# A change to a kernel

A Trainium2 kernel in raw Bass. Each change is traced through the code before it is run; then its result is given, and at the end why.

## The inputs

From the reference program:

~~~python
D_MODEL = 1024
BATCH = 1
SEQ = 512
DEPTH = 1
HEAD_DIM = 64
NA_HEADS = 8
NB_HEADS = 8
NB_KV_HEADS = 2
GRID_W = 64
NA_KH_MAX = 8
NA_KW = 16
WIN = 128
BLOCK = 128
ROPE_THETA = 10000.0
D_FF = 2816
EPS = 1e-6
WIDTH_A = NA_HEADS * HEAD_DIM
WIDTH_BQ = NB_HEADS * HEAD_DIM
WIDTH_BKV = NB_KV_HEADS * HEAD_DIM
D_IN = 3 * WIDTH_A + WIDTH_BQ + 2 * WIDTH_BKV + 2 * D_MODEL
SPLITS = (WIDTH_A, 2 * WIDTH_A, 3 * WIDTH_A,
          3 * WIDTH_A + WIDTH_BQ,
          3 * WIDTH_A + WIDTH_BQ + WIDTH_BKV,
          3 * WIDTH_A + WIDTH_BQ + 2 * WIDTH_BKV,
          3 * WIDTH_A + WIDTH_BQ + 2 * WIDTH_BKV + D_MODEL)
DEPTH_2 = 2
N_MIXERS = 2
CONV_K = 4
M_INNER = 2 * D_MODEL
M_HEADS = 4
M_DV = M_INNER // M_HEADS
M_DK = M_DV // 2
M_CHUNK = 64
R_WIDTH = 3 * D_MODEL // 2
R_BLOCKS = 8
R_BS = R_WIDTH // R_BLOCKS
LRU_C = 8.0
N_A = (DEPTH_2 + 1) // 2
N_B = DEPTH_2 // 2
_drawn_inputs = setup_inputs
def setup_inputs(seed=0):
    out = dict(first_inputs(seed))
    for name, value in second_inputs(seed + 1).items():
        if name != "x":
            out[name + "_2"] = value
    return out
def setup_inputs(seed=0):
    import zlib
    import numpy as np
    out = dict(_drawn_inputs(seed))
    spreads = {}
    factors = {'ffn1_norm': 3.975,
     'mix_norm': 8.0,
     'na_rpb': 5.038,
     'sink_logit': 8.0,
     'ffn2_norm': 4.755,
     'm_conv_b_2': 3.162,
     'm_b_i_2': 64.0,
     'm_skip_2': 3.59,
     'r_b_a_2': 55.734,
     'r_b_x_2': 29.102,
     'm_norm_w_2': 3.101}
    for name, (base, spread) in spreads.items():
        noise = np.random.default_rng([zlib.crc32(name.encode()), seed]).standard_normal(out[name].shape)
        drawn = base * np.exp(spread * noise) if base else spread * noise
        out[name] = __import__('jax').numpy.asarray(drawn.astype(out[name].dtype))
    for name, factor in factors.items():
        out[name] = (out[name] * factor).astype(out[name].dtype)
    return out
~~~

## The kernel

This version passes the check below. Parts that the changes do not touch are left out, as marked.

~~~python
import math
from contextlib import ExitStack, contextmanager
import concourse.bass as bass
from concourse import mybir
F32 = mybir.dt.float32
F32R = mybir.dt.float32r
ACT = mybir.ActivationFunctionType
ALU = mybir.AluOpType
AX_X = mybir.AxisListType.X
P = 128
T = 512
D = 1024
DC = D // P
UB = 8
F_CHUNKS = 22
HD = 64
# ... lines 17 to 19 left out
X_GROUPS = ((0, 1), (1, 2), (2, 4), (4, 6), (6, 8))
M_HEADS = 4
M_DV = 512
M_DK = 256
# ... lines 24 to 30 stand in the diff
U_MERGE = U_GATE + U_BRANCH
U_WOUT = DC
U_PAIR = 8
U_FFN1 = 0
U_MIX = U_FFN1 + U_FFN
# ... lines 36 to 38 left out
U_FFN2 = U_WOUT0 + U_WOUT
U_GATES = U_FFN2 + U_FFN
U_PAIR0 = U_GATES + 81
# ... lines 42 to 48 stand in the diff
G_BR0 = G_MERGE0 + U_GATE
G_WOUT0 = G_MERGE0 + 4 * DC
G_FFN2 = G_WOUT0 + DC
G_GATES = G_FFN2 + G_FFN
# ... lines 53 to 73 left out
V_FFN1, V_MIX, V_FFN2, V_FINAL, V_LN0, V_LN1, V_FINAL2 = (8 * k for k in range(7))
# ... lines 75 to 80 left out
V_ALL = V_PAIR + 4 * V_PER_PAIR
GATE_BLOCKS = [(0, 0), (1, 0), (0, 1), (1, 1), (2, 1), (1, 2), (2, 2)]
# ... lines 83 to 100 left out
def mlstm_evictions():
    order = [("G",)] + [("X", 0, c) for c in range(4)] + [("O", 0, 0)]
# ... lines 103 to 125 left out
class Lin:
    def __init__(self, c, m=0, i=None):
        self.c, self.m, self.i = c, m, i
    def __add__(self, k):
        return Lin(self.c + k, self.m, self.i)
    def v(self, scale=1):
        return self.c * scale if self.i is None else self.i * (self.m * scale) + self.c * scale
    def half(self):
        return Lin(self.c // 2, self.m // 2, self.i)
    @property
    def slot(self):
        assert self.m % 2 == 0
        return self.c % 2
class Steps:
    def __init__(self, engine, sem):
        self.engine, self.sem, self.at = engine, sem, Lin(0)
    def __call__(self, ins):
        ins.then_inc(self.sem, 1)
        self.at = self.at + 1
    def wait(self):
        self.engine.wait_ge(self.sem, self.at.v())
    @contextmanager
    def turns(self, i, n, per):
        start = self.at.c
        self.at = Lin(start, per, i)
# ... lines 151 to 157 stand in the diff
            return scope.enter_context(nc.sbuf_tensor(name, shape, dt))
        def sem(name):
            return ctx.enter_context(nc.semaphore(name))
        vecs = sb("vecs", [P, V_ALL])
# ... lines 162 to 167 left out
        rstd = sb("rstd", [P, T])
# ... lines 169 to 174 left out
        w_raw = sb("w_raw", [P, 2, UB * P])
        w_hi = sb("w_hi", [P, 2, UB * P], F32R)
        w_lo = sb("w_lo", [P, 2, UB * P], F32R)
# ... lines 178 to 191 stand in the diff
            yb_hi = sb("yb_hi", [P, 4, T], F32R, s)
# ... lines 193 to 276 left out
        bank = [banks[:, k, :] for k in range(8)]
# ... lines 278 to 290 left out
        unit_used = sem("unit_used")
# ... lines 292 to 303 left out
        gate_acted = sem("gate_acted")
# ... lines 305 to 310 stand in the diff
        branch_a_done = sem("branch_a_done")
# ... lines 312 to 401 left out
        tokens_squared = sem("tokens_squared")
# ... lines 403 to 408 stand in the diff
        N_PAIRS = len(PAIRS)
# ... lines 410 to 419 left out
        def load_x(engine, k):
            c0, c1 = X_GROUPS[k]
# ... lines 422 to 449 left out
        def _(pe):
            def product(o, pairs, n, last_of_unit=False, start=True, stop=True):
                ins = None
                for k, (b, hi, lo) in enumerate(pairs):
                    wh = w_hi[:, n.slot, b * P:(b + 1) * P]
                    wl = w_lo[:, n.slot, b * P:(b + 1) * P]
                    nc.tensor.matmul(o, wh, hi, start=start and k == 0, stop=False)
                    nc.tensor.matmul(o, wh, lo, start=False, stop=False)
                    ins = nc.tensor.matmul(o, wl, hi, start=False, stop=stop and k == len(pairs) - 1)
                if last_of_unit:
                    ins.then_inc(unit_used, 1)
                return ins
            def unit_ready(n):
                pe.wait_ge(lo_ready, (n + 1).v())
            def bank_free(g):
                pe.wait_ge(bank_read, (g + 1).v())
# ... lines 466 to 497 left out
            def first_units(n, g, nu, q):
                def chunk(e, k):
                    product(bank[HELD_BANKS[e]][:, :], [(k, u_hi[:, k, :], u_lo[:, k, :])], n + e, k == DC - 1,
                            start=k == 0, stop=k == DC - 1)
# ... lines 502 to 517 left out
            def norm_stat(q):
# ... lines 519 to 521 left out
                    nc.tensor.matmul(stat[:, :], ones[:, :], sumsq[:, :], start=True, stop=True).then_inc(stat_ready, 1)
                else:
# ... lines 524 to 549 stand in the diff
                for e in range(2):
                    linear8(Lin(U_MIX + e, 2, i), Lin(G_MIX + e, 2, i))
# ... lines 552 to 555 left out
            for part in range(4):
                n = Lin(U_MIX + 8 + part)
                unit_ready(n)
                for t in range(4):
                    tok = slice(t * P, (t + 1) * P)
                    for c in range(2):
                        k = 2 * part + c
                        wh, wl = w_hi[:, n.slot, c * T:(c + 1) * T], w_lo[:, n.slot, c * T:(c + 1) * T]
# ... lines 564 to 579 left out
            def pair_scores(t):
# ... lines 581 to 586 left out
                for e in range(2):
                    half = slice(HD * e, HD * (e + 1))
# ... lines 589 to 907 left out
                def chunk(k, c):
                    product(bank[RX_BANKS[k]][:, :], [(c, u_hi[:, c, :], u_lo[:, c, :])], Lin(U_PAIR0 + k), c == DC - 1,
                            start=c == 0, stop=c == DC - 1)
# ... lines 911 to 1006 left out
        def _(act):
            act.dma_start(vecs[:, 0:DC], vec_in[:, 0:DC]).then_inc(gains_loaded, 16)
            load_x(act, 0)
            def split_raw(n):
                act.wait_ge(raw_loaded[n.slot], (n.half() + 1).v(16))
                if n.i is not None or n.c >= 2:
                    act.wait_ge(unit_used, (n + (-1)).v())
                nc.scalar.activation(w_hi[:, n.slot, :], w_raw[:, n.slot, :], ACT.Copy).then_inc(hi_ready, 1)
# ... lines 1015 to 1028 left out
            def double_chunk(m):
                act.wait_ge(sq_added, 27 + m.v(2))
                nc.scalar.activation(at_chunk(u_hi, m), at_chunk(x, m), ACT.Copy, scale=gg[:, bass.ds(m.v(), 1)]).then_inc(u_hi_ready, 1)
                nc.scalar.activation(sq[:, m.slot:m.slot + 1, :], at_chunk(x, m), ACT.Square, scale=EPS ** 0.5).then_inc(sq_ready, 1)
                nc.scalar.activation(sqb[:, m.slot:m.slot + 1, :], at_chunk(x, m), ACT.Square,
                                     scale=vecs[:, bass.ds(m.v() + V_FINAL, 1)]).then_inc(sq_ready, 1)
            def ffn(f, q, q_next, nu_next, gcol, u0, g0):
                def gate_silu(i):
# ... lines 1037 to 1043 stand in the diff
                split_raw(Lin(u0 + 2))
                if f == 0:
# ... lines 1046 to 1059 left out
                if f == 0:
                    split_raw(Lin(u0 + 6))
                    gate_silu(1)
                    hid_high(1)
# ... lines 1064 to 1087 stand in the diff
                nc.scalar.activation(u_hi[:, m, :], x[:, m, :], ACT.Copy, scale=vecs[:, V_FFN1 + m:V_FFN1 + m + 1]).then_inc(u_hi_ready, 1)
            act.wait_ge(raw_loaded[0], 16)
            for half, ready in ((slice(0, 4 * P), first_hi), (slice(4 * P, 8 * P), hi_ready)):
                nc.scalar.activation(w_hi[:, 0, half], w_raw[:, 0, half], ACT.Copy).then_inc(ready, 1)
# ... lines 1092 to 1095 left out
            act.dma_start(vecs[:, DC:V_ALL], vec_in[:, DC:V_ALL]).then_inc(vec_loaded, 16)
# ... lines 1097 to 1122 left out
            def attended_hi(q):
                act.wait_ge(attended, 4 * q + 4)
                y = ya_hi if q < 4 else yb_hi
                if q < 4:
                    dst = y[:, q, :].rearrange("p (r j c) -> p j r c", j=4, r=8)
# ... lines 1128 to 1514 left out
        def _(dve):
# ... lines 1516 to 1525 left out
            def split_lo(n):
                dve.wait_ge(hi_ready, (n + 1).v())
                nc.vector.tensor_tensor(w_lo[:, n.slot, :], w_raw[:, n.slot, :], w_hi[:, n.slot, :].bitcast(F32), ALU.subtract)\
                  .then_inc(lo_ready, 1)
            def lo_part(dst, src, hi):
                return nc.vector.tensor_tensor(dst, src, hi.bitcast(F32), ALU.subtract)
            def unit_done(n):
                dve.wait_ge(unit_used, (n + 1).v())
            def scaled(dst, g, b=None):
                return nc.vector.tensor_tensor(dst, bank[g.slot if b is None else b][:, :], rstd[:, :], ALU.mult)
            def u_lo_chunk(nu, m, gcol, g=None):
# ... lines 1537 to 1539 left out
                nc.vector.scalar_tensor_tensor(at_chunk(u_lo, m), at_chunk(x, m), col, at_chunk(u_hi, m).bitcast(F32),
                                               ALU.mult, ALU.subtract).then_inc(u_lo_ready, 1)
            def sums_low(k):
                dve.wait_ge(sums_hi_ready, k)
                lo_part(sums_lo, sumsq[:, :], sums_hi).then_inc(sums_lo_ready, 1)
            def norm_rstd(q):
                dve.wait_ge(rms_ready, q + 1)
                nc.vector.reciprocal(rstd[:, :], rms[:, :]).then_inc(rstd_ready, 1)
                dve.wait_ge(rstd_ready, q + 1)
            def add_to_x(m, g, factor, b=None):
                nc.vector.scalar_tensor_tensor(at_chunk(x, m), bank[g.slot if b is None else b][:, :].unsqueeze(1), factor, at_chunk(x, m),
# ... lines 1551 to 1559 stand in the diff
                    scaled(gate[:, :], None, HELD_BANKS[2 * i]).then_inc(bank_read, 1)
                    if split is not None:
                        split_lo(Lin(u0 + split))
# ... lines 1563 to 1569 stand in the diff
                    activated(i)
                if f > 0:
                    sums_low(2)
                split_lo(Lin(u0 + 2))
# ... lines 1574 to 1580 left out
                if f == 0:
                    held(1, 6, gate_ahead=True)
                    split_lo(Lin(u0 + 7))
                    unit_done(Lin(u0 + 5))
# ... lines 1585 to 1612 stand in the diff
                    step.wait()
                    ins = nc.vector.scalar_tensor_tensor(dst, src[:, c, j:j + T], w(j), dst, ALU.mult, ALU.add)
# ... lines 1615 to 1667 left out
            def gate_scaled_at(u):
                unit_done(Lin(U_MERGE0 + u))
                dst = gate_a[:, u, :] if u < DC else gate_b[:, u - DC, :]
# ... lines 1671 to 2246 left out
        def _(pool):
            step = Steps(pool, pool_step)
            def norm_sum(q, chunks=DC):
# ... lines 2250 to 2252 left out
                for m in range(chunks):
# ... lines 2254 to 2261 stand in the diff
            pool.dma_start(mask_b[:, :], maskb_in).then_inc(tab_loaded, 16)
            for h in range(4):
                pool.dma_start(bias[:, h // 2, h % 2, :], bias_in[h]).then_inc(bias_loaded[h // 2], 16)
            pool.wait_ge(tab_loaded, 32)
            pool.wait_ge(rstd_ready, 2)
            for k in range(2):
                nc.gpsimd.tensor_tensor(rope[:, k, :], rope[:, k, :], rstd[:, :], ALU.mult).then_inc(rope_scaled, 1)
# ... lines 2269 to 2273 left out
            for h in range(4, 8):
# ... lines 2275 to 2281 stand in the diff
                for k, (total, part) in enumerate(((sumsq, sq), (sumsqb, sqb))):
                    pool.wait_ge(sq_ready, 24 + 2 * m + k + 1)
                    pool.wait_ge(sq_added, 27 + 2 + 2 * m + k)
                    nc.gpsimd.tensor_tensor(total[:, :], total[:, :], part[:, m % 2, :], ALU.add).then_inc(sq_added, 1)
            pool.wait_ge(stat_ready, 5)
            pool.dma_start(causal[:, :], causal_in).then_inc(causal_loaded, 16)
# ... lines 2288 to 2356 left out
def blocks(w, pairs):
    import numpy as np
    u = np.zeros((P, UB * P), np.float32)
    for k, (r, c) in enumerate(pairs):
        u[:, k * P:(k + 1) * P] = w[r * P:(r + 1) * P, c * P:(c + 1) * P]
    return u
def wide(w, r0):
    import numpy as np
    return np.concatenate([w[r0 * P:(r0 + 1) * P], w[(r0 + 1) * P:(r0 + 2) * P]], axis=1)
def weight_stream(a):
    import numpy as np
    units = []
# ... lines 2369 to 2380 stand in the diff
    for c in range(8):
        columns(w, c)
    for part in range(4):
# ... lines 2384 to 2416 left out
    for p in range(4):
# ... lines 2418 to 2420 left out
        for wg in (a["r_w_a_2"][0], a["r_w_x_2"][0]):
            pair = np.zeros((3 * P, 3 * P), np.float32)
# ... lines 2423 to 2425 left out
    for part in range(2):
        for c in range(DC):
            columns(a["r_w_out_2"][0], c, range(6 * part, 6 * part + 6))
    while len(units) < U_ALL:
# ... lines 2430 to 2435 stand in the diff
    def put(col, vec):
        v[:, col:col + len(vec) // P] = vec.reshape(-1, P).T
    for col, vec in ((V_FFN1, a["ffn1_norm"][0]), (V_MIX, a["mix_norm"][0]), (V_FFN2, a["ffn2_norm"][0]),
# ... lines 2439 to 2445 left out
        col, part = V_HEAD + h * V_PER_HEAD, slice(h * M_DV, (h + 1) * M_DV)
# ... lines 2447 to 2453 left out
        col, part = V_PAIR + p * V_PER_PAIR, slice(p * 3 * P, (p + 1) * 3 * P)
# ... lines 2455 to 2473 left out
def tables():
    import numpy as np
    half = HD // 2
# ... lines 2477 to 2483 left out
    return rope.astype(np.float32), mask, np.eye(P, dtype=np.float32), np.where(k >= q, 0, far).astype(np.float32)
def kernel(**inputs):
    import numpy as np
    import concourse.bacc as bacc
    from concourse.bass_utils import run_bass_kernel_spmd
    a = {k: np.asarray(v) for k, v in inputs.items()}
    rope, mask, ident, causal = tables()
# ... lines 2491 to 2496 stand in the diff
    }
# ... lines 2498 to 2503 left out
~~~

## The check

Each version is built for the chip and then run in the instruction-level simulator with its race detector on. The run must end, and the outputs must be finite and agree with the reference within bounds. A version can fail by a data race, a semaphore race, a deadlock, NaN or inf, wrong values, a read of memory that it has not written, or a refusal by the build. The simulator fills memory that was never written with NaN and refuses most reads of bytes that still belong to an earlier tile. The race detector takes semaphore waits and drains, with what follows from them, as order. Queue order serves between TensorE's matmuls and transposes, except in the row-tile case below; on another engine it does not order a compute instruction's write after an earlier compute instruction's read, whatever the distance. It also counts as data races, when nothing orders them, two engines on one PSUM bank and 32-partition quadrant, reads included; two matmuls from different row tiles of one tiling mode into one bank and quadrant; and two Pool instructions in which different Q7 cores both read or both write the same 16 partitions, the cores being counted from each operand's start partition. A wait on an engine's compute instruction covers its earlier compute instructions. Most reads of SBUF or PSUM bytes last written under another tensor's name are refused, padding included.

## Change 1, to the kernel above

~~~diff
--- before.py
+++ after.py
@@ -24,7 +24,10 @@
 RG_CHUNKS = 12
 KEY_COL0 = (0, 8, 24, 32)
 BIAS_OF = (0, 1, 1, 2)
-U_FFN = 2 * F_CHUNKS + 3 * DC
+F_PLAIN = 6
+N_SP = 8
+DOWN_PARTS = (range(0, F_PLAIN), range(F_PLAIN, 14), range(14, F_CHUNKS))
+U_FFN = 2 * F_PLAIN + 3 * DC
 U_QKV = 18
 U_GATE = 2 * DC
 U_BRANCH = DC
@@ -42,7 +45,7 @@
 U_ROUT = U_PAIR0 + 4 * U_PAIR
 U_END = U_ROUT + 2 * DC
 U_ALL = U_END
-G_FFN = 2 * F_CHUNKS + DC
+G_FFN = 2 * F_PLAIN + 3 * DC
 G_FFN1 = 0
 G_MIX = G_FFN1 + G_FFN
 G_MERGE0 = G_MIX + 14
@@ -151,7 +154,22 @@
         yield
         assert self.at.c - start == per, (self.at.c - start, per)
         self.at = Lin(start + n * per)
-def build_program(nc, x_in, w_in, vec_in, bias_in, rope_in, maskb_in, ident_in, causal_in, out):
+def sp_products():
+    seq = [(5, 0), (1, 0), (6, 0), (2, 0), (7, 0)]
+    for p in range(N_SP - 1):
+        seq += [(1, p + 1), (4, p), (5, p + 1), (6, p + 1), (3, p), (7, p + 1), (2, p + 1)]
+    return seq + [(4, N_SP - 1), (3, N_SP - 1)]
+SP_SEQ = sp_products()
+N_PROD = len(SP_SEQ)
+SP_AT = {kp: j for j, kp in enumerate(SP_SEQ)}
+SP_SLOT = [(j + 2) % 4 for j in range(N_PROD - 1)] + [2]
+SP_SLOT_FREE = [max([i for i in range(j) if SP_SLOT[i] == SP_SLOT[j]], default=None) for j in range(N_PROD)]
+SP_LAST_IN = [max(j for j in range(N_PROD) if SP_SLOT[j] == k) for k in range(2)]
+DOWN1_AFTER = SP_AT[1, 5]
+DOWN1_SLOT_FREE = [max(j for j in range(DOWN1_AFTER + 1) if SP_SLOT[j] == k) for k in range(2)]
+SP_BANKS = ((3, 4), (5, 6), (7, 2))
+H1, H2 = slice(0, T // 2), slice(T // 2, T)
+def build_program(nc, x_in, w_in, mat_in, vec_in, bias_in, rope_in, maskb_in, ident_in, causal_in, out):
     ctx = ExitStack()
     with ctx:
         def sb(name, shape, dt=F32, scope=ctx):
@@ -178,14 +196,34 @@
         u_hi = sb("u_hi", [P, DC, T], F32R)
         u_lo = sb("u_lo", [P, DC, T], F32R)
         with ExitStack() as s:
-            hid_hi = sb("hid_hi", [P, F_CHUNKS, T], F32R, s)
-            hid_lo = sb("hid_lo", [P, F_CHUNKS, T], F32R, s)
-            gate = sb("gate", [P, T], F32, s)
-            gate_act = sb("gate_act", [P, T], F32, s)
-            up = sb("up", [P, T], F32, s)
-            hid = sb("hid", [P, T], F32, s)
-            sqb = sb("sqb", [P, 2, T], F32, s)
-            sumsqb = sb("sumsqb", [P, T], F32, s)
+            hid_hi = sb("hid_hi", [P, 8, T], F32R, s)
+            hid_lo = sb("hid_lo", [P, 8, T], F32R, s)
+            m1 = sb("m1", [P, 2, UB * P], F32, s)
+            m2 = sb("m2", [P, UB * P], F32, s)
+            m3 = sb("m3", [P, UB * P], F32, s)
+            m4 = sb("m4", [P, UB * P], F32, s)
+            mx = sb("mx", [P, UB * P], F32, s)
+            xs_hi = sb("xs_hi", [P, 4, UB * P], F32R, s)
+            with ExitStack() as s2:
+                xs_lo = sb("xs_lo", [P, 4, UB * P], F32R, s2)
+            with ExitStack() as s2:
+                xs = sb("xs", [P, 4, UB * P], F32, s2)
+                with ExitStack() as s3:
+                    w_hi2 = sb("w_hi2", [P, 2, UB * P], F32R, s3)
+                    w_lo2 = sb("w_lo2", [P, 2, UB * P], F32R, s3)
+                with ExitStack() as s3:
+                    uf = sb("uf", [P, DC, T], F32, s3)
+                    with ExitStack() as s4:
+                        gate = sb("gate", [P, T], F32, s4)
+                        gate_act = sb("gate_act", [P, T], F32, s4)
+                        up = sb("up", [P, T], F32, s4)
+                        hid = sb("hid", [P, T], F32, s4)
+                        sqb = sb("sqb", [P, 2, T], F32, s4)
+                        sumsqb = sb("sumsqb", [P, T], F32, s4)
+                    with ExitStack() as s4:
+                        acc = sb("acc", [P, 2, 2, T], F32, s4)
+                        part3 = sb("part3", [P, 2, T], F32, s4)
+                        ga1 = sb("ga1", [P, T], F32, s4)
         with ExitStack() as s:
             ya_hi = sb("ya_hi", [P, 4, T], F32R, s)
             ya_lo = sb("ya_lo", [P, 4, T], F32R, s)
@@ -305,6 +343,21 @@
         hid_ready = sem("hid_ready")
         hid_hi_ready = sem("hid_hi_ready")
         hid_lo_ready = sem("hid_lo_ready")
+        m1_loaded = [sem("m1_loaded0"), sem("m1_loaded1")]
+        m2_loaded = sem("m2_loaded")
+        m3_loaded = sem("m3_loaded")
+        m4_loaded = sem("m4_loaded")
+        mx_ready = sem("mx_ready")
+        m_summed = sem("m_summed")
+        combo_hi = sem("combo_hi")
+        combo_lo = sem("combo_lo")
+        snapped = sem("snapped")
+        c_ready = sem("c_ready")
+        m_hi = sem("m_hi")
+        m_lo = sem("m_lo")
+        m_used = sem("m_used")
+        uf_ready = sem("uf_ready")
+        xs_sum = sem("xs_sum")
         rcol_ready = sem("rcol_ready")
         vb_turned = sem("vb_turned")
         vb_ready = sem("vb_ready")
@@ -403,6 +456,22 @@
         tokens_summed = sem("tokens_summed")
         stored = sem("stored")
         block = ctx.enter_context(nc.Block())
+        def slot_of(pair, pair2, j):
+            k = SP_SLOT[j]
+            return pair[:, k, :] if k < 2 else pair2[:, k - 2, :]
+        def product_source(k, p):
+            return (None, m1[:, p % 2, :], m2[:, :], m2[:, :], m4[:, :], mx[:, :], m1[:, p % 2, :], m3[:, :])[k]
+        def quarter(t, kh, half):
+            return t[:, 4 * kh:4 * kh + 4, half]
+        def combo(t, k):
+            return t[:, k, :].rearrange("p (k t) -> p k t", k=4)
+        def hids(f, p, k):
+            return PER_F * f + F_PLAIN + 2 * p + k
+        def pairs_split(f, p):
+            return (F_PLAIN + N_SP) * f + F_PLAIN + p + 1
+        PER_F = F_PLAIN + 2 * N_SP
+        QUARTERS = ((0, H1), (1, H1), (1, H2))
+        T1, T2, T3, T4 = range(4)
         def grid(ap, c0, n):
             return ap.rearrange("p (r c) -> p r c", r=8)[:, :, c0:c0 + n]
         PAIRS = [(kind, m, j) for kind in ("a", "b") for m in range(4) for j in range(4)]
@@ -524,26 +593,72 @@
                     pe.wait_ge(sums_lo_ready, min(q, 4))
                     nc.tensor.matmul(stat[:, :], ones_r[:, :], sums_hi, start=True, stop=False)
                     nc.tensor.matmul(stat[:, :], ones_r[:, :], sums_lo, start=False, stop=True).then_inc(stat_ready, 1)
+            def pair_product(f, j):
+                k, p = SP_SEQ[j]
+                q = N_SP * f + p
+                o = bank[SP_BANKS[{2: 1, 5: 2, 3: 2}.get(k, 0)][p % 2]]
+                pe.wait_ge(m_lo, N_PROD * f + j + 1)
+                if j == 0:
+                    pe.wait_ge(combo_lo, 7 * (f + 1))
+                if k == 1 and p >= 2:
+                    pe.wait_ge(gate_acted, hids(f, p - 2, 2))
+                if k == 2 and p >= 2:
+                    pe.wait_ge(c_ready, 3 * (q - 2) + 1)
+                if k == 3:
+                    pe.wait_ge(c_ready, 3 * q + 2)
+                if k == 4:
+                    pe.wait_ge(snapped, 3 * q + 3)
+                if k == 5 and p >= 2:
+                    pe.wait_ge(c_ready, 3 * (q - 2) + 3)
+                if k == 6:
+                    pe.wait_ge(snapped, 3 * q + 1)
+                if k == 7:
+                    pe.wait_ge(snapped, 3 * q + 2)
+                wh, wl = slot_of(w_hi, w_hi2, j), slot_of(w_lo, w_lo2, j)
+                fresh = k in (1, 2, 5)
+                for c in range(2):
+                    for kk in range(4):
+                        if k <= 3:
+                            kh, half = QUARTERS[k - 1]
+                            hi, lo = u_hi[:, 4 * kh + kk, half], u_lo[:, 4 * kh + kk, half]
+                        else:
+                            t = (T4, T1, T2, T3)[k - 4]
+                            hi, lo = xs_hi[:, t, kk * 256:(kk + 1) * 256], xs_lo[:, t, kk * 256:(kk + 1) * 256]
+                        b = slice((2 * kk + c) * P, (2 * kk + c + 1) * P)
+                        half_bank = o[:, c * 256:(c + 1) * 256]
+                        nc.tensor.matmul(half_bank, wh[:, b], hi, start=fresh and kk == 0, stop=False, skip_group_check=True)
+                        nc.tensor.matmul(half_bank, wh[:, b], lo, start=False, stop=False, skip_group_check=True)
+                        ins = nc.tensor.matmul(half_bank, wl[:, b], hi, start=False, stop=kk == 3, skip_group_check=True)
+                ins.then_inc(m_used, 1)
+            def down_columns(f, part, u0, g0):
+                chunks = DOWN_PARTS[part]
+                for m in range(DC):
+                    n, g = Lin(u0 + 2 * F_PLAIN + DC * part + m), Lin(g0 + 2 * F_PLAIN + DC * part + m)
+                    unit_ready(n)
+                    bank_free(g)
+                    for k in range(len(chunks)):
+                        if m == 0 and part == 0:
+                            pe.wait_ge(hid_lo_ready, (F_PLAIN + N_SP) * f + k + 1)
+                        if m == 0 and part > 0 and k % 2 == 0:
+                            pe.wait_ge(hid_lo_ready, pairs_split(f, 4 * (part - 1) + k // 2))
+                        product(bank[g.slot][:, :], [(k, hid_hi[:, k, :], hid_lo[:, k, :])], n, k == len(chunks) - 1,
+                                start=k == 0, stop=k == len(chunks) - 1)
             def ffn(f, q, nu, u0, g0):
                 if f == 0:
                     program_start()
                 else:
                     first_units(Lin(u0), Lin(g0), nu, q)
-                with pe.Fori(3 if f == 0 else 2, F_CHUNKS) as i:
+                with pe.Fori(3 if f == 0 else 2, F_PLAIN) as i:
                     n, g = Lin(u0, 2, i), Lin(g0, 2, i)
                     linear8(n, g)
                     linear8(n + 1, g + 1)
-                with pe.Fori(0, DC // 2) as i:
-                    for e in range(2):
-                        n, g = Lin(u0 + 2 * F_CHUNKS + 3 * e, 6, i), Lin(g0 + 2 * F_CHUNKS + e, 2, i)
-                        bank_free(g)
-                        for part in range(3):
-                            unit_ready(n + part)
-                            for k in range(8 * part, min(8 * part + 8, F_CHUNKS)):
-                                if e == 0 and (k % 8 == 0 or k >= F_CHUNKS - 3):
-                                    pe.wait_ge(hid_lo_ready, F_CHUNKS * f + (k + 1 if k >= F_CHUNKS - 3 else min(k + 8, F_CHUNKS - 3)))
-                                product(bank[g.slot][:, :], [(k - 8 * part, hid_hi[:, k, :], hid_lo[:, k, :])],
-                                        n + part, k % 8 == 7 or k == F_CHUNKS - 1, start=k == 0, stop=k == F_CHUNKS - 1)
+                down_columns(f, 0, u0, g0)
+                for j in range(DOWN1_AFTER + 1):
+                    pair_product(f, j)
+                down_columns(f, 1, u0, g0)
+                for j in range(DOWN1_AFTER + 1, N_PROD):
+                    pair_product(f, j)
+                down_columns(f, 2, u0, g0)
             ffn(0, 0, 0, U_FFN1, G_FFN1)
             first_units(Lin(U_MIX), Lin(G_MIX), 1, 1)
             with pe.Fori(2, 4) as i:
@@ -1037,7 +1152,7 @@
                     act.wait_ge(bank_read, g0 + 2 * i + 3)
                     nc.scalar.activation(gate_act[:, :], gate[:, :], ACT.Silu).then_inc(gate_acted, 1)
                 def hid_high(i):
-                    act.wait_ge(hid_ready, f * F_CHUNKS + i + 1)
+                    act.wait_ge(hid_ready, f * PER_F + i + 1)
                     nc.scalar.activation(hid_hi[:, i:i + 1, :], hid[:, :].unsqueeze(1), ACT.Copy).then_inc(hid_hi_ready, 1)
                 if f > 0:
                     sums_high(27)
@@ -1064,24 +1179,143 @@
                     gate_silu(2)
                     split_raw(Lin(u0 + 7))
                     hid_high(2)
-                with act.Fori(3 if f == 0 else 1, F_CHUNKS) as i:
+                with act.Fori(3 if f == 0 else 1, F_PLAIN) as i:
                     n, g = Lin(u0, 2, i), Lin(g0, 2, i)
                     split_raw(n + 2)
                     act.wait_ge(bank_read, (g + 3).v())
                     nc.scalar.activation(gate_act[:, :], gate[:, :], ACT.Silu).then_inc(gate_acted, 1)
                     split_raw(n + 3)
-                    act.wait_ge(hid_ready, Lin(f * F_CHUNKS + 1, 1, i).v())
+                    act.wait_ge(hid_ready, Lin(f * PER_F + 1, 1, i).v())
                     nc.scalar.activation(hid_hi[:, bass.ds(i, 1), :], hid[:, :].unsqueeze(1), ACT.Copy).then_inc(hid_hi_ready, 1)
+                pairs_high(f, u0)
                 with act.Fori(0, DC // 2) as i:
                     for e in range(2):
-                        n, g = Lin(u0 + 2 * F_CHUNKS + 3 * e, 6, i), Lin(g0 + 2 * F_CHUNKS + e, 2, i)
-                        for part in range(3):
-                            split_raw(n + part + 2)
+                        n, g = Lin(u0 + 2 * F_PLAIN + 2 * DC + e, 2, i), Lin(g0 + 2 * F_PLAIN + 2 * DC + e, 2, i)
+                        split_raw(n + 2)
                         act.wait_ge(bank_read, (g + 3).v())
                         if f == 0:
                             norm_chunk(q_next, Lin(e, 2, i), nu_next, gcol)
                         else:
                             double_chunk(Lin(e, 2, i))
+            def pairs_high(f, u0):
+                down = [u0 + 2 * F_PLAIN + DC * part for part in range(3)]
+                def mat_high(j):
+                    k, p = SP_SEQ[j]
+                    q = N_SP * f + p
+                    if k == 1:
+                        act.wait_ge(m1_loaded[p % 2], 16 * (q // 2 + 1))
+                    if k == 2:
+                        act.wait_ge(m2_loaded, 16 * (q + 1))
+                    if k == 3:
+                        act.wait_ge(m_summed, 3 * q + 3)
+                    if k == 4:
+                        act.wait_ge(m4_loaded, 16 * (q + 1))
+                    if k == 5:
+                        act.wait_ge(mx_ready, 32 * (q + 1))
+                    if k == 6:
+                        act.wait_ge(m_summed, 3 * q + 2)
+                    if k == 7:
+                        act.wait_ge(m_summed, 3 * q + 1)
+                    if j == 0:
+                        act.wait_ge(combo_lo, 7 * (f + 1))
+                    if SP_SLOT_FREE[j] is not None:
+                        act.wait_ge(m_used, N_PROD * f + SP_SLOT_FREE[j] + 1)
+                    if j in (2, 3):
+                        act.wait_ge(unit_used, down[0] + DC - 3 + j)
+                    if j in (DOWN1_AFTER + 1, DOWN1_AFTER + 2):
+                        act.wait_ge(unit_used, down[1] + DC - 2 + j - DOWN1_AFTER)
+                    nc.scalar.activation(slot_of(w_hi, w_hi2, j), product_source(k, p), ACT.Copy).then_inc(m_hi, 1)
+                def combo_high(k, order):
+                    act.wait_ge(xs_sum, 4 * f + order)
+                    nc.scalar.activation(xs_hi[:, k, :], xs[:, k, :], ACT.Copy).then_inc(combo_hi, 1)
+                def quarter_high(k):
+                    act.wait_ge(uf_ready, DC * (f + 1))
+                    act.wait_ge(unit_used, down[0])
+                    kh, half = QUARTERS[k]
+                    nc.scalar.activation(quarter(u_hi, kh, half), quarter(uf, kh, half), ACT.Copy).then_inc(combo_hi, 1)
+                def ran(k, p):
+                    act.wait_ge(m_used, N_PROD * f + SP_AT[k, p] + 1)
+                def snap_p1(p):
+                    ran(1, p)
+                    if p >= 2:
+                        act.wait_ge(hid_lo_ready, pairs_split(f, p - 2))
+                    nc.scalar.activation(acc[:, p % 2, 0, :], bank[SP_BANKS[0][p % 2]][:, :], ACT.Copy).then_inc(snapped, 1)
+                def snap_p6(p):
+                    ran(6, p)
+                    if p >= 2:
+                        act.wait_ge(hid_lo_ready, pairs_split(f, p - 2))
+                    nc.scalar.activation(acc[:, p % 2, 1, :], bank[SP_BANKS[0][p % 2]][:, :], ACT.Copy).then_inc(snapped, 1)
+                def snap_p7(p):
+                    ran(7, p)
+                    if p >= 2:
+                        act.wait_ge(hid_ready, hids(f, p - 2, 2))
+                    nc.scalar.activation(part3[:, p % 2, :], bank[SP_BANKS[0][p % 2]][:, :], ACT.Copy).then_inc(snapped, 1)
+                def silu_first(p):
+                    ran(4, p)
+                    if p >= 1:
+                        act.wait_ge(hid_ready, hids(f, p - 1, 1))
+                    nc.scalar.activation(ga1[:, :], bank[SP_BANKS[0][p % 2]][:, :], ACT.Silu).then_inc(gate_acted, 1)
+                def silu_second(p):
+                    act.wait_ge(c_ready, 3 * (N_SP * f + p) + 2)
+                    nc.scalar.activation(part3[:, p % 2, :], part3[:, p % 2, :], ACT.Silu).then_inc(gate_acted, 1)
+                def pair_high(p):
+                    c0 = 2 * (p % 4)
+                    act.wait_ge(hid_ready, hids(f, p, 2))
+                    nc.scalar.activation(hid_hi[:, c0:c0 + 2, :].rearrange("p c (h t) -> p h c t", h=2),
+                                         acc[:, p % 2, :, :].rearrange("p h (c t) -> p h c t", c=2), ACT.Copy).then_inc(hid_hi_ready, 1)
+                for m in range(DC - 2):
+                    split_raw(Lin(down[0] + 2 + m))
+                    if m < 4:
+                        combo_high((T1, T3, T2, T4)[m], m + 1)
+                    else:
+                        quarter_high(m - 4)
+                quarter_high(2)
+                for j in range(4):
+                    mat_high(j)
+                snap_p1(0)
+                mat_high(4)
+                for p in range(N_SP - 1):
+                    at = SP_AT[1, p + 1]
+                    snap_p6(p)
+                    mat_high(at)
+                    if at == DOWN1_AFTER:
+                        act.wait_ge(m_used, N_PROD * f + DOWN1_SLOT_FREE[0] + 1)
+                        split_raw(Lin(down[1]))
+                        snap_p7(p)
+                        pair_high(p - 1)
+                        act.wait_ge(m_used, N_PROD * f + DOWN1_SLOT_FREE[1] + 1)
+                        split_raw(Lin(down[1] + 1))
+                        snap_p1(p + 1)
+                        silu_second(p)
+                        for m in range(DC - 2):
+                            split_raw(Lin(down[1] + 2 + m))
+                    mat_high(at + 1)
+                    if at != DOWN1_AFTER:
+                        snap_p7(p)
+                        if p >= 1:
+                            pair_high(p - 1)
+                    mat_high(at + 2)
+                    mat_high(at + 3)
+                    if at != DOWN1_AFTER:
+                        snap_p1(p + 1)
+                        silu_second(p)
+                    mat_high(at + 4)
+                    silu_first(p)
+                    mat_high(at + 5)
+                    mat_high(at + 6)
+                p = N_SP - 1
+                snap_p6(p)
+                mat_high(N_PROD - 2)
+                snap_p7(p)
+                mat_high(N_PROD - 1)
+                pair_high(p - 1)
+                silu_second(p)
+                act.wait_ge(m_used, N_PROD * f + SP_LAST_IN[0] + 1)
+                split_raw(Lin(down[2]))
+                silu_first(p)
+                act.wait_ge(m_used, N_PROD * f + SP_LAST_IN[1] + 1)
+                split_raw(Lin(down[2] + 1))
+                pair_high(p)
             def start_high(m):
                 if m < 2 or m % 2 == 0:
                     act.wait_ge(x_loaded[m if m < 2 else m // 2 + 1], 16)
@@ -1551,9 +1785,9 @@
                                                ALU.mult, ALU.add).then_inc(bank_read, 1)
             def ffn(f, q, nu_next, gcol, u0, g0, g_next=None):
                 def activated(i):
-                    dve.wait_ge(gate_acted, f * F_CHUNKS + i + 1)
+                    dve.wait_ge(gate_acted, f * PER_F + i + 1)
                     nc.vector.tensor_tensor(hid[:, :], gate_act[:, :], up[:, :], ALU.mult).then_inc(hid_ready, 1)
-                    dve.wait_ge(hid_hi_ready, f * F_CHUNKS + i + 1)
+                    dve.wait_ge(hid_hi_ready, f * (F_PLAIN + N_SP) + i + 1)
                     lo_part(hid_lo[:, i:i + 1, :], hid[:, :].unsqueeze(1), hid_hi[:, i:i + 1, :]).then_inc(hid_lo_ready, 1)
                 def held(i, split, gate_ahead=False):
                     unit_done(Lin(u0 + 2 * i))
@@ -1563,7 +1797,7 @@
                     unit_done(Lin(u0 + 2 * i + 1))
                     scaled(up[:, :], None, HELD_BANKS[2 * i + 1]).then_inc(bank_read, 1)
                     if gate_ahead:
-                        dve.wait_ge(gate_acted, f * F_CHUNKS + i + 1)
+                        dve.wait_ge(gate_acted, f * PER_F + i + 1)
                         unit_done(Lin(u0 + 2 * i + 2))
                         scaled(gate[:, :], Lin(g0 + 2 * i + 2)).then_inc(bank_read, 1)
                     dve.wait_ge(bank_read, g0 + 2 * i + 4)
@@ -1585,28 +1819,170 @@
                     scaled(up[:, :], Lin(g0 + 5)).then_inc(bank_read, 1)
                     dve.wait_ge(bank_read, g0 + 8)
                     activated(2)
-                with dve.Fori(3 if f == 0 else 1, F_CHUNKS) as i:
-                    n, g = Lin(u0, 2, i), Lin(g0, 2, i)
+                def chunk(i, n, g):
                     split_lo(n + 2)
                     unit_done(n)
                     scaled(gate[:, :], g).then_inc(bank_read, 1)
                     split_lo(n + 3)
                     unit_done(n + 1)
                     scaled(up[:, :], g + 1).then_inc(bank_read, 1)
-                    dve.wait_ge(gate_acted, Lin(f * F_CHUNKS + 1, 1, i).v())
+                    acted = f * PER_F + i + 1 if n.i is None else Lin(f * PER_F + 1, 1, i).v()
+                    split = f * (F_PLAIN + N_SP) + i + 1 if n.i is None else Lin(f * (F_PLAIN + N_SP) + 1, 1, i).v()
+                    at = slice(i, i + 1) if n.i is None else bass.ds(i, 1)
+                    dve.wait_ge(gate_acted, acted)
                     dve.wait_ge(bank_read, (g + 4).v())
                     nc.vector.tensor_tensor(hid[:, :], gate_act[:, :], up[:, :], ALU.mult).then_inc(hid_ready, 1)
-                    dve.wait_ge(hid_hi_ready, Lin(f * F_CHUNKS + 1, 1, i).v())
-                    lo_part(hid_lo[:, bass.ds(i, 1), :], hid[:, :].unsqueeze(1), hid_hi[:, bass.ds(i, 1), :])\
-                        .then_inc(hid_lo_ready, 1)
+                    dve.wait_ge(hid_hi_ready, split)
+                    lo_part(hid_lo[:, at, :], hid[:, :].unsqueeze(1), hid_hi[:, at, :]).then_inc(hid_lo_ready, 1)
+                def full(m):
+                    nc.vector.scalar_tensor_tensor(uf[:, m, :], x[:, m, :], vecs[:, norm_col + m:norm_col + m + 1], rstd[:, :],
+                                                   ALU.mult, ALU.mult).then_inc(uf_ready, 1)
+                norm_col = V_FFN1 if f == 0 else V_FFN2
+                with dve.Fori(3 if f == 0 else 1, F_PLAIN - 2) as i:
+                    chunk(i, Lin(u0, 2, i), Lin(g0, 2, i))
+                for i in range(F_PLAIN - 2, F_PLAIN):
+                    for m in range(4):
+                        full(4 * (i - F_PLAIN + 2) + m)
+                    chunk(i, Lin(u0 + 2 * i), Lin(g0 + 2 * i))
+                pairs_low(f, u0, g0)
                 with dve.Fori(0, DC // 2) as i:
                     for e in range(2):
-                        n, g = Lin(u0 + 2 * F_CHUNKS + 3 * e, 6, i), Lin(g0 + 2 * F_CHUNKS + e, 2, i)
-                        for part in range(3):
-                            split_lo(n + part + 2)
-                        unit_done(n + 2)
+                        n, g = Lin(u0 + 2 * F_PLAIN + 2 * DC + e, 2, i), Lin(g0 + 2 * F_PLAIN + 2 * DC + e, 2, i)
+                        split_lo(n + 2)
+                        unit_done(n)
                         add_to_x(Lin(e, 2, i), g, 0.5)
                         u_lo_chunk(nu_next, Lin(e, 2, i), gcol, g_next)
+            def pairs_low(f, u0, g0):
+                down = [u0 + 2 * F_PLAIN + DC * part for part in range(3)]
+                g_down = [g0 + 2 * F_PLAIN + DC * part for part in range(3)]
+                def mat_low(j):
+                    k, p = SP_SEQ[j]
+                    dve.wait_ge(m_hi, N_PROD * f + j + 1)
+                    lo_part(slot_of(w_lo, w_lo2, j), product_source(k, p), slot_of(w_hi, w_hi2, j)).then_inc(m_lo, 1)
+                def first_sums(p):
+                    q = N_SP * f + p
+                    dve.wait_ge(m1_loaded[p % 2], 16 * (q // 2 + 1))
+                    dve.wait_ge(m3_loaded, 16 * (q + 1))
+                    nc.vector.tensor_tensor(m3[:, :], m1[:, p % 2, :], m3[:, :], ALU.subtract).then_inc(m_summed, 1)
+                    dve.wait_ge(mx_ready, 32 * (q + 1))
+                    dve.wait_ge(m_lo, N_PROD * f + SP_AT[1, p] + 1)
+                    nc.vector.tensor_tensor(m1[:, p % 2, :], mx[:, :], m1[:, p % 2, :], ALU.subtract).then_inc(m_summed, 1)
+                def last_sum(p):
+                    q = N_SP * f + p
+                    dve.wait_ge(m_summed, 3 * q + 2)
+                    dve.wait_ge(m_lo, N_PROD * f + SP_AT[2, p] + 1)
+                    nc.vector.tensor_tensor(m2[:, :], m2[:, :], m1[:, p % 2, :], ALU.subtract).then_inc(m_summed, 1)
+                def combo_sum(k):
+                    b11, b12, b21, b22 = [quarter(uf, kh, half) for kh in range(2) for half in (H1, H2)]
+                    dve.wait_ge(uf_ready, DC * (f + 1))
+                    if k == T2:
+                        dve.wait_ge(xs_sum, 4 * f + 1)
+                    if k == T4:
+                        dve.wait_ge(xs_sum, 4 * f + 3)
+                    left, right = {T1: (b12, b11), T3: (b22, b12), T2: (b22, combo(xs, T1)), T4: (b21, combo(xs, T2))}[k]
+                    nc.vector.tensor_tensor(combo(xs, k), left, right, ALU.subtract).then_inc(xs_sum, 1)
+                def combo_low(k, order):
+                    dve.wait_ge(combo_hi, 7 * f + order)
+                    lo_part(xs_lo[:, k, :], xs[:, k, :], xs_hi[:, k, :]).then_inc(combo_lo, 1)
+                def quarter_low(k):
+                    kh, half = QUARTERS[k]
+                    dve.wait_ge(combo_hi, 7 * f + 4 + k + 1)
+                    lo_part(quarter(u_lo, kh, half), quarter(uf, kh, half), quarter(u_hi, kh, half)).then_inc(combo_lo, 1)
+                def ran(k, p):
+                    dve.wait_ge(m_used, N_PROD * f + SP_AT[k, p] + 1)
+                def up_first(p):
+                    ran(2, p)
+                    dve.wait_ge(snapped, 3 * (N_SP * f + p) + 1)
+                    nc.vector.tensor_tensor(acc[:, p % 2, 0, :], bank[SP_BANKS[1][p % 2]][:, :], acc[:, p % 2, 0, :], ALU.add)\
+                      .then_inc(c_ready, 1)
+                def gate_second(p):
+                    ran(5, p)
+                    dve.wait_ge(snapped, 3 * (N_SP * f + p) + 3)
+                    nc.vector.tensor_tensor(part3[:, p % 2, :], bank[SP_BANKS[2][p % 2]][:, :], part3[:, p % 2, :], ALU.add)\
+                      .then_inc(c_ready, 1)
+                def up_second(p):
+                    ran(3, p)
+                    dve.wait_ge(snapped, 3 * (N_SP * f + p) + 2)
+                    nc.vector.tensor_tensor(acc[:, p % 2, 1, :], bank[SP_BANKS[2][p % 2]][:, :], acc[:, p % 2, 1, :], ALU.add)\
+                      .then_inc(c_ready, 1)
+                def hid_first(p):
+                    dve.wait_ge(c_ready, 3 * (N_SP * f + p) + 1)
+                    dve.wait_ge(gate_acted, hids(f, p, 2))
+                    nc.vector.tensor_tensor(acc[:, p % 2, 0, :], acc[:, p % 2, 0, :], ga1[:, :], ALU.mult).then_inc(hid_ready, 1)
+                def hid_second(p):
+                    dve.wait_ge(c_ready, 3 * (N_SP * f + p) + 3)
+                    dve.wait_ge(gate_acted, hids(f, p, 1))
+                    nc.vector.tensor_tensor(acc[:, p % 2, 1, :], acc[:, p % 2, 1, :], part3[:, p % 2, :], ALU.mult).then_inc(hid_ready, 1)
+                def pair_low(p):
+                    c0 = 2 * (p % 4)
+                    dve.wait_ge(hid_hi_ready, pairs_split(f, p))
+                    lo_part(hid_lo[:, c0:c0 + 2, :].rearrange("p c (h t) -> p h c t", h=2),
+                            acc[:, p % 2, :, :].rearrange("p h (c t) -> p h c t", c=2),
+                            hid_hi[:, c0:c0 + 2, :].rearrange("p c (h t) -> p h c t", h=2)).then_inc(hid_lo_ready, 1)
+                def down_add(part, m):
+                    unit_done(Lin(down[part] + m))
+                    add_to_x(Lin(m), Lin(g_down[part] + m), 0.5)
+                for m in range(DC):
+                    if m < DC - 2:
+                        split_lo(Lin(down[0] + 2 + m))
+                    if m < 4:
+                        combo_sum((T1, T3, T2, T4)[m])
+                    else:
+                        combo_low((T1, T3, T2, T4)[m - 4], m - 3)
+                    if m >= 5:
+                        quarter_low(m - 5)
+                    down_add(0, m)
+                first_sums(0)
+                for j in range(4):
+                    mat_low(j)
+                last_sum(0)
+                mat_low(4)
+                for p in range(N_SP - 1):
+                    at = SP_AT[1, p + 1]
+                    mat_low(at)
+                    if p >= 1:
+                        up_second(p - 1)
+                        hid_second(p - 1)
+                    if at == DOWN1_AFTER:
+                        split_lo(Lin(down[1]))
+                        pair_low(p - 1)
+                        split_lo(Lin(down[1] + 1))
+                        up_first(p)
+                        gate_second(p)
+                        first_sums(p + 1)
+                        for m in range(DC):
+                            if m < DC - 2:
+                                split_lo(Lin(down[1] + 2 + m))
+                            down_add(1, m)
+                    mat_low(at + 1)
+                    if at != DOWN1_AFTER:
+                        if p >= 1:
+                            pair_low(p - 1)
+                        first_sums(p + 1)
+                    mat_low(at + 2)
+                    if at != DOWN1_AFTER:
+                        up_first(p)
+                        gate_second(p)
+                    mat_low(at + 3)
+                    mat_low(at + 4)
+                    mat_low(at + 5)
+                    hid_first(p)
+                    mat_low(at + 6)
+                    last_sum(p + 1)
+                p = N_SP - 1
+                mat_low(N_PROD - 2)
+                up_second(p - 1)
+                hid_second(p - 1)
+                mat_low(N_PROD - 1)
+                pair_low(p - 1)
+                up_first(p)
+                gate_second(p)
+                split_lo(Lin(down[2]))
+                hid_first(p)
+                up_second(p)
+                hid_second(p)
+                split_lo(Lin(down[2] + 1))
+                pair_low(p)
             def convolve(dst, src, w, b, c):
                 step(nc.vector.tensor_scalar(dst, src[:, c, 0:T], w(0), b, ALU.mult, ALU.add))
                 for j in range(1, 4):
@@ -2254,8 +2630,38 @@
                     pool.wait_ge(sq_ready, DC * q + m + 1)
                     pool.wait_ge(sq_added, 9 * q + m + 1)
                     nc.gpsimd.tensor_tensor(sumsq[:, :], sumsq[:, :], sq[:, m % 2, :], ALU.add).then_inc(sq_added, 1)
+            def load_matrices(f):
+                def load(dst, p, k, sem):
+                    pool.dma_start(dst, mat_in[4 * (N_SP * f + p) + k]).then_inc(sem, 16)
+                def a11(p):
+                    if p >= 2:
+                        pool.wait_ge(m_summed, 3 * (N_SP * f + p - 2) + 3)
+                    load(m1[:, p % 2, :], p, 0, m1_loaded[p % 2])
+                def split(k, p):
+                    pool.wait_ge(m_lo, N_PROD * f + SP_AT[k, p] + 1)
+                a11(0)
+                for p in range(N_SP):
+                    q = N_SP * f + p
+                    if p >= 1:
+                        pool.wait_ge(m_summed, 3 * (q - 1) + 2)
+                        split(5, p - 1)
+                    load(mx[:, :], p, 2, mx_ready)
+                    pool.wait_ge(mx_ready, 32 * q + 16)
+                    pool.dma_start(mx[:, :], mat_in[4 * q + 3], accum_op=ALU.add).then_inc(mx_ready, 16)
+                    if p >= 1:
+                        split(7, p - 1)
+                    load(m3[:, :], p, 2, m3_loaded)
+                    if p >= 1:
+                        split(4, p - 1)
+                    load(m4[:, :], p, 3, m4_loaded)
+                    if p < N_SP - 1:
+                        a11(p + 1)
+                    if p >= 1:
+                        split(3, p - 1)
+                    load(m2[:, :], p, 1, m2_loaded)
             pool.dma_start(ident[:, :], ident_in).then_inc(ident_loaded, 16)
             norm_sum(0)
+            load_matrices(0)
             norm_sum(1)
             pool.wait_ge(stat_ready, 2)
             pool.dma_start(rope[:, :, :], rope_in).then_inc(tab_loaded, 16)
@@ -2275,7 +2681,10 @@
                 pool.wait_ge(biased, 4 * (h // 2 - 1))
                 pool.dma_start(bias[:, h // 2 % 2, h % 2, :], bias_in[h]).then_inc(bias_loaded[h // 2 % 2], 16)
             norm_sum(2)
+            pool.wait_ge(unit_used, U_FFN2)
+            load_matrices(1)
             pool.wait_ge(stat_ready, 3)
+            pool.wait_ge(hid_ready, hids(1, N_SP - 1, 1))
             nc.gpsimd.memset(sumsq[:, :], 0.0).then_inc(sq_added, 1)
             nc.gpsimd.memset(sumsqb[:, :], 0.0).then_inc(sq_added, 1)
             for m in range(DC):
@@ -2369,12 +2778,12 @@
     def columns(w, c, rows=range(8)):
         units.append(blocks(w, [(r, c) for r in rows]))
     def ffn(gate_w, up_w, down_w):
-        for c in range(F_CHUNKS):
+        for c in range(F_PLAIN):
             columns(gate_w, c)
             columns(up_w, c)
-        for c in range(DC):
-            for part in range(3):
-                columns(down_w, c, range(8 * part, min(8 * part + 8, F_CHUNKS)))
+        for rows in DOWN_PARTS:
+            for c in range(DC):
+                columns(down_w, c, rows)
     order = np.concatenate([np.arange(HD * h, HD * (h + 1)) for j in range(4) for h in (j, j + 4)])
     ffn(a["ffn1_w_gate"][0], a["ffn1_w_up"][0], a["ffn1_w_down"][0])
     w = a["w_in"][0]
@@ -2430,6 +2839,11 @@
         units.append(np.zeros((P, UB * P), np.float32))
     assert len(units) == U_ALL
     return np.stack(units)
+def pair_matrices(a):
+    import numpy as np
+    return np.stack([blocks(w, [(4 * kh + k, F_PLAIN + 2 * p + c) for k in range(4) for c in range(2)])
+                     for ffn in ("ffn1", "ffn2") for p in range(N_SP)
+                     for w in (a[ffn + "_w_up"][0], a[ffn + "_w_gate"][0]) for kh in range(2)])
 def vectors(a):
     import numpy as np
     v = np.zeros((P, V_ALL), np.float32)
@@ -2491,6 +2905,7 @@
     arrays = {
         "x_t": np.ascontiguousarray(a["x"][0].T),
         "weights": weight_stream(a),
+        "matrices": pair_matrices(a),
         "vectors": vectors(a),
         "neighbour_bias": neighbourhood_bias(a["na_rpb"][0]),
         "rope_table": rope, "band_mask": mask, "identity": ident, "causal_mask": causal,
~~~

### Trace

1. Hunks in order.
 - Constants: `F_PLAIN=6`, `N_SP=8`, `DOWN_PARTS` (chunks 0-5, 6-13, 14-21), `U_FFN=G_FFN=36`.
 - `sp_products` and the slot tables; `mat_in` argument.
 - SBUF: `hid_*` shrink to 8 chunks; new `m1..m4`, `mx`, `xs_hi`; `xs_lo` shares bytes with `xs`, `w_hi2/w_lo2` with `uf`, `acc/part3/ga1` with `gate..sumsqb`.
 - Fifteen new semaphore names, with `m1_loaded` a pair.
 - Helper functions (`slot_of`, `product_source`, `quarter`).
 - PE: `pair_product` in banks 2-7, `down_columns` in the g-slot banks.
 - ACT: `pairs_high`. DVE: `full`, `pairs_low`. Pool: `load_matrices`.
 - Host: new weight order and `pair_matrices`.

2. Sequence tables. Five products come first, seven for each of p=0..6, then two: `N_PROD`=5+49+2=56. `SP_AT[1,5]`=5+28=33. Slots are (j+2)%4: j=0 gets 2, j=1 gets 3, j=2 gets 0, j=3 gets 1; j=54 gets 0; j=55 is forced to 2. So `SP_LAST_IN`=[54,51] and `DOWN1_SLOT_FREE`=[30,31]. These match the waits before `split_raw(Lin(down[1]))` and `split_raw(Lin(down[2]))`.

3. Is the algebra right? With A11, A12 the up halves and A21, A22 the gate halves, `mx`=A21+A22, `m3`=A11-A21, `m1` becomes `mx`-A11, and `m2` becomes A12 minus that. T1=b12-b11, T3=b22-b12, T2=b22-T1, and T4=b21-T2 (sign turned, so P4 is added). This is Winograd's scheme: up first P1+P2; U2=P1+P6; U3=U2+P7; gate second U3+P5; up second U2+P5+P3; gate first U3+P4. The scheme needs P6, P7 and P4 to accumulate on P1 in one bank, and P3 on P5 in another.

4. Shared bytes, `xs`/`xs_lo`. Could `combo_low(T2)` at m=6 overwrite xs T2 while T4's sum still reads it? DVE's m=4 `split_lo` waits on `hi_ready` from an ACT instruction after `combo_high(T4,4)`, which waits `xs_sum` 4. T4's sum is then complete. T1's reader, T2, is covered by T4's `dve.wait_ge(xs_sum, 4 * f + 3)`.

5. `uf` against `w_hi2`. The first writer of slot 2 is `mat_high(0)`, behind `act.wait_ge(combo_lo, 7 * (f + 1))`. All seven low parts are done then, and the sums reading `uf` precede them. Sizes are 8+8 KiB against 16 KiB. `acc` is first written by `snap_p1(0)` after product 1, which PE issues after down part 0, itself behind `hid_lo_ready` of all six plain chunks. On the way out, `sumsqb` is cleared after `hid_ready` hids(1,7,1), the last read of `ga1`; `sqb` follows `pair_high(7)`, which waits for the last read of `part3`.

6. Loads. Can `mx` be overwritten too early? The Pool waits `m_summed` 3(q-1)+2 and the m_lo of product 5. `m3`, `m4` and `m2` wait on the splits of 7, 4 and 3. `m1[p%2]` waits for pair p-2's `last_sum`, which follows the splits of products 6 and 2. The accumulating DMA waits `32 * q + 16` first, so the overwrite has landed before it reads.

7. Could the chain at p=4 stall? ACT after `mat_high(33)` needs products 30 and 31, then `snap_p7(4)` (j=31), then `pair_high(3)`, which needs `hid_second(3)`. DVE reaches that after `mat_low(33)` and `up_second(3)` (product 30). PE's part 1 needs `pairs_split(f,3)`, which `pair_low(3)` supplies. No cycle appears. `hid_hi` slots for pair 4 are rewritten after `snap_p7(5)` (j=38), behind down part 1 on PE.

8. Bank reuse: P1 of pair p waits `gate_acted` hids(p-2,2), the silu that read the bank; P2 waits `up_first`; P5 waits `up_second` of p-2. P6 waits `snap_p1`, P7 waits `snap_p6`, P4 waits `snap_p7`, and P3 waits `gate_second`. The order of `snapped` increments is P1, P6, P7 per pair, matching 3q+1..3q+3.

9. Now the start flags inside `pair_product`. The code has `for c in range(2)` outside `for kk in range(4)`, and `half_bank = o[:, c * 256:(c + 1) * 256]`, both halves in one 2 KiB bank. The first matmul of each half carries `start=fresh and kk == 0`.

10. Run P1 of pair 0 (bank 3). c=0, kk=0: start clears the bank's bits, writes columns 0-255 and sets their bits; eleven more matmuls accumulate correctly. c=1, kk=0: start again. The Trainium skill's PSUM page states that a `first_mm` matmul clears the bits of the whole 2 KiB bank on the quadrants written, whichever bytes it writes. The bits of columns 0-255 go clear; the data stays. c=1 then ends with bits set only on columns 256-511. `snap_p1(0)` still reads correct P1 in both halves.

11. Run P6 of pair 0 on the same bank, `fresh` False, start=False throughout. c=0, kk=0, first matmul: bits clear, so columns 0-255 are overwritten with the first partial of P6, and its remaining matmuls add. The left half holds P6 alone instead of P1+P6; the right half holds P1+P6. `snap_p6` copies this into `acc[:, 0, 1, :]`. P7 then adds onto the wrong left half (bits are now set), and so does P4. The P5/P3 bank has the same fault: P3's left half overwrites P5.

12. Does anything restore the bits? Between P1 and P6, PE writes no other matmul to bank 3; for pair 0 the neighbours are P5 (bank 7) and P2 (bank 5). ACT copies do not change the bits. `skip_group_check=True` is only an argument to the call and alters neither flag. The middle pair p=4 and the last p=7 repeat the pattern in the other bank parity, so it is certain on every schedule.

13. Size of the error. The left half is chunk c=0 of each pair, so eight of the 22 hidden chunks lose P1 from up-second, gate-first and gate-second, and lose P5 from up-second. That affects both FFNs. Everything stays finite: each left-half value is still a sum of real products.

14. Weighing. The SBUF total cannot be formed with lines left out, and lies under no certain fault. Orders traced above hold. The certain fault is the second start in a shared bank, which drops terms in half the columns of every pair. The forecast is finite but wrong output. The remaining doubt is whether the simulator clears bits over the full bank, as the chip does.

Verdict before the run: it gives wrong values (chance of passing: 21 in 100).

### Result

The version deadlocked.

~~~text
DeadlockException: Deadlock detected!
simulate(): machine quiescent with 10 timeline(s) still parked — deadlock:
  Core 0: DVE waits for an instruction of its own.
  The program has branches, so an instruction said to be still to come may never run.
  Core 0: DVE is stuck at I-12906 (TensorTensor, kernel.py:1869): m_lo (Sem146) is 0 and must be >= 2. DVE I-12908 (TensorTensor, kernel.py:1765) would add 1, but comes 1 instruction after this wait, on the same engine; 111 more instructions would add to it.
  Core 0: ACT is stuck at I-10304 (EventSemaphore, just before kernel.py:1227): m_summed (Sem140) is 1 and must be >= 2. DVE I-12906 (TensorTensor, kernel.py:1869) would add 1, but DVE is stuck at it; 46 more instructions would add to it.
  Core 0: PE is stuck at I-521 (EventSemaphore, just before kernel.py:629): m_lo (Sem146) is 0 and must be >= 1. DVE I-12908 (TensorTensor, kernel.py:1765) would add 1, but comes 1 instruction after I-12906, where DVE is stuck; 111 more instructions would add to it.
  Core 0: SP is stuck at I-16630 (FusedRegOps, just before kernel.py:503): lo_ready (Sem116) is 20 and must be >= 21. DVE I-13081 (TensorTensor, kernel.py:1762) would add 1, but comes 104 i
~~~

## Trying a fix

DVE stands at I-12906, the second subtraction of `first_sums(0)`: `m_lo` is 0 and must reach `SP_AT[1, 0] + 1` = 2. Only `mat_low(0)` and `mat_low(1)` supply that count, and the change issues them after `first_sums(0)`. PE needs `m_lo` 1 for product 0; ACT needs `m_summed` 2 for product 6. The message is cut inside SP's line. The wait itself protects A11 from being overwritten, so the cure is order: two splits, the sums, two splits. Later calls already follow `mat_low(at)`. That wait counts a split older than the first subtraction, whose read of `m1` the second overwrites; DVE queue order does not cover this, so the patch also waits for `m_summed`. The second bank start of steps 9 to 12 is mended too.

~~~diff
--- before.py
+++ after.py
@@ -627,5 +627,5 @@
                         b = slice((2 * kk + c) * P, (2 * kk + c + 1) * P)
                         half_bank = o[:, c * 256:(c + 1) * 256]
-                        nc.tensor.matmul(half_bank, wh[:, b], hi, start=fresh and kk == 0, stop=False, skip_group_check=True)
+                        nc.tensor.matmul(half_bank, wh[:, b], hi, start=fresh and c == 0 and kk == 0, stop=False, skip_group_check=True)
                         nc.tensor.matmul(half_bank, wh[:, b], lo, start=False, stop=False, skip_group_check=True)
                         ins = nc.tensor.matmul(half_bank, wl[:, b], hi, start=False, stop=kk == 3, skip_group_check=True)
@@ -1867,4 +1867,5 @@
                     dve.wait_ge(mx_ready, 32 * (q + 1))
                     dve.wait_ge(m_lo, N_PROD * f + SP_AT[1, p] + 1)
+                    dve.wait_ge(m_summed, 3 * q + 1)
                     nc.vector.tensor_tensor(m1[:, p % 2, :], mx[:, :], m1[:, p % 2, :], ALU.subtract).then_inc(m_summed, 1)
                 def last_sum(p):
@@ -1933,7 +1934,9 @@
                         quarter_low(m - 5)
                     down_add(0, m)
+                mat_low(0)
+                mat_low(1)
                 first_sums(0)
-                for j in range(4):
-                    mat_low(j)
+                mat_low(2)
+                mat_low(3)
                 last_sum(0)
                 mat_low(4)
~~~

Splits 0 and 1 need no sum, so `m_lo` reaches 2, then `m_summed` 2 frees ACT. The new wait counts the instruction just before it, so it cannot stall. With one start per fresh bank, the right half meets clear bits and overwrites, and the left half keeps its bits for P6, P7, P4 and P3. The risk lies in attention buffers sharing bytes with the second FFN's `m1` and `uf`, whose last reads are partly left out. Chance of passing: 70 in 100.

The patched version passed the check.

The run confirms the new prologue order: the deadlock is gone, and no fault shows behind it. The patched version was not run on a chip. The forecast's risk rested on left-out lines.

## Why change 1 failed

The message shows the deciding rule: a wait on an engine's own queue cannot be met by an instruction queued behind it. The Trainium skill adds that VectorE's queue is strict FIFO, so a chip would hang too (not run). Before the change no such wait stood here: `split_lo` waits for `hi_ready`, which ACT raises. `product` started its group once on a whole bank, so no second start could clear bits of a sum still to be continued.

The trace in hindsight. No step visited `first_sums` on the DVE queue. Step 2 worked through the tables that put `(1, 0)` at j=1 but set no DVE wait beside them, and step 6 used the splits only to clear the Pool's loads. Step 7 asked about a stall at p=4 alone, where the loop's order holds; the prologue had an order of its own. Step 14's "Orders traced above hold" passed over this place, and its ranking put first a fault that execution never reaches.

Steps 9 to 12 found a second fault, sound by the bank rule that step 10 names. Step 12 is wrong on the parity of p=4: `p % 2` is 0 there, so that pair uses the banks of pair 0, and of the two pairs named p=7 alone uses the others. The fault is the same in both. The patched version removes it with `start=fresh and c == 0 and kk == 0`; the c=1 half then overwrites on clear bits. No run shows that fault's wrong values.

To carry over. When a software pipeline has a hand-written prologue, replay it per engine from zero: for each wait, check that enough of that semaphore's increments come from earlier instructions on the same queue, or from instructions that other engines can reach before this wait is passed.
